# A change to a kernel

A Trainium2 kernel in raw Bass. Each change is traced through the code before it is run; then its result is given, and at the end why.

## The inputs

From the reference program:

~~~python
D_MODEL = 1024
BATCH = 1
SEQ = 1024
DEPTH = 1
DEC_BATCH = 8
DEC_SEQ = 1
PAST_LEN = 8192
PAGE_SIZE = 128
NSA_HEADS = 8
NSA_KV_HEADS = 2
NSA_HPG = NSA_HEADS // NSA_KV_HEADS
HEAD_DIM = 64
NSA_WIDTH = NSA_HEADS * HEAD_DIM
CMP_BLOCK = 32
CMP_STRIDE = 16
CMP_HID = 256
SEL_BLOCK = 64
SEL_TOPN = 16
WINDOW = 512
Q_BLOCK = 64
MLSTM_HEADS = 4
MLSTM_DK = 128
MLSTM_DV = 128
MLSTM_WIDTH = MLSTM_HEADS * MLSTM_DV
MLSTM_CHUNK = 64
FFN_HIDDEN = ((8 * D_MODEL + 3 * 256 - 1) // (3 * 256)) * 256
REL_BUCKETS = 32
REL_MAX_DIST = 1024
N_KV_GROUPS = 6
OFF_QA = 0
OFF_KVA = OFF_QA + NSA_WIDTH
OFF_GA = OFF_KVA + N_KV_GROUPS * NSA_KV_HEADS * HEAD_DIM
OFF_QB = OFF_GA + 3 * NSA_HEADS
OFF_KB = OFF_QB + MLSTM_HEADS * MLSTM_DK
OFF_VB = OFF_KB + MLSTM_HEADS * MLSTM_DK
OFF_IFB = OFF_VB + MLSTM_WIDTH
OFF_OB = OFF_IFB + 2 * MLSTM_HEADS
OFF_MG = OFF_OB + MLSTM_WIDTH
N_IN = OFF_MG + 2 * D_MODEL
NEG = -1e30
BIG = 1e9
EPS = 1e-6
~~~

The reference program's inputs, by name, type and shape:

~~~text
x_prompt: float32 [1, 1024, 1024]
x_sample: float32 [8, 1, 1024]
c_prompt: float32 [1, 1024]
c_sample: float32 [8, 1024]
cache_nsa_kv: float32 [1, 640, 128, 4, 2, 64]
cache_nsa_win: float32 [1, 8, 512, 2, 2, 64]
state_mlstm_C: float32 [1, 8, 4, 128, 128]
state_mlstm_n: float32 [1, 8, 4, 128]
state_mlstm_m: float32 [1, 8, 4]
page_table: int32 [8, 64]
rel_bias: float32 [32, 8]
w_ada: float32 [1, 1024, 6144]
b_ada: float32 [1, 6144]
norm_mix_g: float32 [1, 1024]
norm_ffn_g: float32 [1, 1024]
w_in: float32 [1, 1024, 5408]
mlstm_gate_b: float32 [1, 8]
cmp_pe: float32 [1, 2, 32, 64]
cmp_w1: float32 [1, 2, 32, 64, 256]
cmp_w2: float32 [1, 2, 256, 64]
mlstm_norm_g: float32 [1, 512]
w_branch_a: float32 [1, 512, 1024]
w_branch_b: float32 [1, 512, 1024]
w_out: float32 [1, 1024, 1024]
w_ffn_in: float32 [1, 1024, 5632]
w_ffn_out: float32 [1, 2816, 1024]
w_ada_final: float32 [1024, 2048]
b_ada_final: float32 [2048]
norm_final_g: float32 [1024]
~~~

## The kernel

This version passes the check below. Parts that the changes do not touch are left out, as marked.

~~~python
from contextlib import ExitStack
import numpy as np
import concourse.bass as bass
from concourse import mybir
F32 = mybir.dt.float32
F32R = mybir.dt.float32r
I32 = mybir.dt.int32
U32 = mybir.dt.uint32
ALU = mybir.AluOpType
ACT = mybir.ActivationFunctionType
AX = mybir.AxisListType
P = 128
D = 1024
T = 1024
# ... lines 15 to 17 left out
NTI = T // P
GT = TT // 3
NG = 3
H = 8
G = 2
HD = 64
# ... lines 24 to 27 left out
STRIDE = 16
NPIECE = PAST // STRIDE
NCMP = NPIECE - 1
NCP = T // STRIDE - 1
# ... lines 32 to 36 left out
MD = 128
# ... lines 38 to 47 left out
NEG = -1e30
FLOOR = -1e20
# ... lines 50 to 52 left out
NFWD = 1152
# ... lines 54 to 56 left out
class Chain:
    def __init__(self, eng, sem, base=0):
        self.eng, self.sem, self.base, self.n, self.per = eng, sem, base, 0, None
    def start(self, i, per):
        self.i, self.per, self.n = i, per, 0
    def step(self, ins):
        ins.then_inc(self.sem, 1)
        self.n += 1
    def link(self, ins):
        self.step(ins)
        if self.per is None:
            self.eng.wait_ge(self.sem, self.base + self.n)
        else:
            self.eng.wait_ge(self.sem, self.i * self.per + self.base + self.n)
    def done(self):
        assert self.per == self.n, (self.per, self.n)
class Core:
    def __init__(self, nc, ins, outs):
        self.nc, self.i, self.o = nc, ins, outs
        self.ctx = ExitStack()
        self.stage_sems = []
    def sem(self, name, start=0):
        s = self.nc.alloc_semaphore(name=name)
        if start:
            self.nc.gpsimd.sem_inc(s, start)
        self.stage_sems.append(s)
        return s
    def lasting_sem(self, name):
        return self.nc.alloc_semaphore(name=name)
# ... lines 86 to 89 left out
    def sb(self, name, shape, dt=F32, ctx=None):
        return (ctx or self.ctx).enter_context(self.nc.sbuf_tensor(name, shape, dt))
    def ps(self, name, shape):
        return self.ctx.enter_context(self.nc.psum_tensor(name, shape, F32))
    def dram(self, name, shape, dt=F32):
        return self.nc.dram_tensor(name, shape, dt).ap()
def shared_buffers(k):
    k.bank = [k.ps(f"bank{n}", [P, 512]) for n in range(8)]
    k.ident = k.sb("ident", [P, P])
# ... lines 99 to 106 left out
    k.sel = k.sb("csel", [P, 9])
    k.biasfwd_d = k.dram("biasfwd_d", (H, NFWD))
# ... lines 109 to 111 left out
    for kv in range(2):
# ... lines 113 to 116 left out
def cache_compress(k):
    nc = k.nc
    NI, NJ = 2 * B, 8
    NK = NI * NJ
    HP = NPIECE // 2
# ... lines 122 to 142 left out
        cT, sel = k.cT, k.sel
# ... lines 144 to 157 left out
        block = ctx.enter_context(nc.Block())
# ... lines 159 to 182 left out
        def _(sp):
            nc.disable_value_cache = True
            sp.dma_start(pt[:, :], k.i["page_table"].rearrange("b n -> (b n)").rearrange("(o n) -> o n", o=1)).then_inc(s_pt, 16)
            sp.wait_ge(s_pt, 16)
            for t in range(NI):
                load_pages(sp, ET.SP, t, s_psp)
            nc.disable_value_cache = False
            sp.wait_ge(s_kst, 16 * NI)
# ... lines 191 to 508 left out
        block = ctx.enter_context(nc.Block())
        @block.sync
        def _(sp):
            for ti in range(NTI):
                if ti >= 3:
                    sp.wait_ge(s_xt, 2 * (ti - 2))
                sp.dma_start(xrow[:, ti % 3], k.i["x_prompt"][0, P * ti:P * ti + P, :]).then_inc(s_x[ti % 3], 16)
                if ti == 0:
                    sp.dma_start(xsrow, k.i["x_sample"].rearrange("b o d -> (b o) d")).then_inc(s_xs, 16)
# ... lines 518 to 533 left out
        def _(dve):
            for f in range(2 * NTI):
                ti, half = f // 2, f % 2
                dve.wait_ge(s_xt, f + 1)
                dve.tensor_copy(xT[:, 4 * half:4 * half + 4, P * ti:P * ti + P],
                                k.bank[f % 4][:, :].rearrange("p (q t) -> p q t", q=4)).then_inc(s_xc, 1)
            dve.wait_ge(s_xt, 2 * NTI + 1)
            dve.tensor_copy(xT[:, :, T:TT], k.bank[4][:, 0:B * DK].rearrange("p (c t) -> p c t", c=DK)).then_inc(s_xc, 1)
def norm(k, tag, src, n, dst, keep=None, load=None, rest=None):
# ... lines 543 to 552 left out
        block = ctx.enter_context(nc.Block())
        if keep is not None:
            @block.sync
            def _(sp):
                sp.dma_start(keep, src[:, :, :]).then_inc(s_keep, 16)
                for g in range(NG):
                    t = slice(GT * g, GT * g + GT)
                    sp.wait_ge(s_rest, DK * (g + 1))
                    sp.dma_start(k.uH_d[:, :, t], dst[:, :, t].bitcast(F32)).then_inc(k.s_ust, 16)
                    sp.dma_start(k.uL_d[:, :, t], rest[:, :, t].bitcast(F32)).then_inc(k.s_ust, 16)
                sp.wait_ge(s_keep, 16)
        if load is not None:
            @block.sync
            def _(sp):
                for g in range(NG):
                    sp.dma_start(src[:, :, GT * g:GT * g + GT], load[:, :, GT * g:GT * g + GT]).then_inc(s_load[g], 16)
# ... lines 569 to 583 left out
            def scale(g):
                w = GT if g < NG - 1 else T - GT * (NG - 1)
                for c in range(DK):
                    f = g * DK + c
                    act.wait_ge(s_mul, f + 1)
                    act.activation(dst[:, c, GT * g:GT * g + w], tmp[:, f % 4, 0:w], ACT.Identity, scale=k.modA[:, n, c, 0:1],
                                   bias=k.modT[:, shift + c, 0:1]).then_inc(s_out, 1)
# ... lines 591 to 615 left out
        def _(pe):
            for g in range(NG):
                for c in range(DK):
                    pe.wait_ge(s_sqd if c % 2 else s_sq, (g * DK + c) // 2 + 1)
                    pe.matmul(k.bank[g][:, 0:GT], k.ones[:, :], sq[:, (g * DK + c) % 4, :],
                              start=(c == 0), stop=(c == DK - 1)).then_inc(s_sum, 1)
# ... lines 622 to 678 left out
    NU = 13
    s_w, s_gb = [k.sem(f"s_mw{j}") for j in range(2)], k.sem("s_gb")
    s_wh, s_wl = k.sem("s_mwh"), k.sem("s_mwl")
    s_fill, s_ev, s_tr, s_trs, s_one = (k.sem(f"s_m{x}") for x in ("fill", "ev", "tr", "trs", "one"))
    s_sm, s_gbb, s_gbs, s_add = (k.sem(f"s_m{x}") for x in ("smst", "gbb", "gbs", "add"))
# ... lines 684 to 692 left out
        block = ctx.enter_context(nc.Block())
# ... lines 694 to 701 left out
            def load(u):
                if u < 12:
                    off = (OFF_QB, OFF_KB, OFF_VB)[u // 4] + P * (u % 4)
                    sp.dma_start(w[:, u % 2], w_v[:, :, off:off + P]).then_inc(s_w[u % 2], 16)
                else:
                    sp.dma_start(w[:, 0, :, 0:24], w_v[:, :, OFF_GA:OFF_QB]).then_inc(s_w[0], 16)
                    sp.dma_start(w[:, 0, :, 24:32], w_v[:, :, OFF_IFB:OFF_OB]).then_inc(s_w[0], 16)
# ... lines 709 to 812 left out
def mlstm_scan(k):
    nc = k.nc
    s_tri, s_chain, s_lf, s_bc, s_e = k.sem("s_tri"), k.sem("s_mchain"), k.sem("s_lf"), k.sem("s_bc"), k.sem("s_me")
    s_diag, s_crow, s_cmrow, s_q, s_S, s_B, s_A, s_swT = (k.sem(f"s_m_{x}") for x in ("diag", "crow", "cm", "q", "S", "B", "A", "swT"))
    s_E, s_w, s_swTs, s_kw, s_QC = (k.sem(f"s_m_{x}") for x in ("E", "w", "swTs", "kw", "QC"))
# ... lines 818 to 822 left out
    NC = T // P
    W = MD + 1
# ... lines 825 to 837 left out
        bc = k.sb("bcum", [P, NC, MH], ctx=ctx)
# ... lines 839 to 849 left out
        mx = k.sb("mx", [P, MH], ctx=ctx)
# ... lines 851 to 861 left out
        PER = 16
        block = ctx.enter_context(nc.Block())
# ... lines 864 to 1087 left out
def mlstm_decode(k):
    nc = k.nc
    W = MD + 1
# ... lines 1091 to 1111 left out
        block = ctx.enter_context(nc.Block())
# ... lines 1113 to 1180 left out
        def _(act):
            act.wait_ge(s_chain, 1)
            act.activation(g1[:, :], g1[:, :], ACT.Exp, scale=-1.0).then_inc(s_e, 1)
            act.wait_ge(s_e, 1)
            act.activation(g1[:, :], g1[:, :], ACT.Ln, bias=1.0).then_inc(s_e, 1)
            act.wait_ge(s_chain, 7)
            act.activation(ein[:, :, :], ein[:, :, :], ACT.Exp).then_inc(s_e, 1)
            act.wait_ge(s_chain, 19)
            act.activation(t1[:, :, :], t1[:, :, :], ACT.Sqrt).then_inc(s_rt, 1)
# ... lines 1190 to 1216 left out
def nsa_project(k):
    nc = k.nc
    w_v = k.i["w_in"][0].rearrange("(k p) n -> p k n", p=P)
    NU = 10
    s_w, s_wh, s_wl = [k.sem(f"s_n_w{j}") for j in range(2)], k.sem("s_n_wh"), k.sem("s_n_wl")
    s_fill, s_ev, s_tr, s_trs, s_out = (k.sem(f"s_n_{x}") for x in ("fill", "ev", "tr", "trs", "out"))
    s_gate, s_qs, s_u = k.sem("s_n_gate"), k.sem("s_n_qs"), [k.sem(f"s_n_u{g}") for g in range(NG)]
    with ExitStack() as ctx:
# ... lines 1225 to 1228 left out
        w = k.sb("nw", [P, 2, DK, P], ctx=ctx)
        wH = k.sb("nwH", [P, 2, DK, P], F32R, ctx=ctx)
        wL = k.sb("nwL", [P, 2, DK, P], F32R, ctx=ctx)
        block = ctx.enter_context(nc.Block())
        turned = [(n, ti) for n in range(2) for ti in range(NTI + 1)]
        @block.sync
        def _(sp):
            def load(u):
                if u < 4:
                    for g in range(G):
                        sp.dma_start(w[:, u % 2, :, HD * g:HD * g + HD], w_v[:, :, 256 * g + HD * u:256 * g + HD * u + HD]).then_inc(s_w[u % 2], 16)
                else:
                    off = OFF_KVA + P * (u - 4)
                    sp.dma_start(w[:, u % 2], w_v[:, :, off:off + P]).then_inc(s_w[u % 2], 32)
# ... lines 1243 to 1252 left out
            win = k.o["win_sample"][0].rearrange("b w v g d -> b w (v g d)")
# ... lines 1254 to 1256 left out
            kv = k.o["kv_prompt"][0, 0].rearrange("(c p) v g d -> p c (v g d)", p=P)
# ... lines 1258 to 1264 left out
        def _(pe):
            def turn(r):
                half, ti = turned[r]
                m = P if ti < NTI else B
                if r >= 4:
                    pe.wait_ge(s_trs, r - 3)
                for n in range(3):
                    mm = pe.transpose(k.bank[4 + r % 4][0:m, P * n:P * n + P], kvT[:, 3 * half + n, P * ti:P * ti + m], k.ident[:, :])
                mm.then_inc(s_tr, 1)
# ... lines 1274 to 1294 left out
        def _(act):
            def round_w(u):
# ... lines 1297 to 1299 left out
                act.activation(wH[:, u % 2], w[:, u % 2], ACT.Copy).then_inc(s_wh, 1)
            round_w(0)
            act.activation(k.small[:, :, 0:24], k.small[:, :, 0:24], ACT.Sigmoid).then_inc(s_gate, 1)
            round_w(1)
            for u in range(NU):
                for g in range(NG):
                    t = slice(GT * g, GT * g + GT)
                    act.wait_ge(s_fill, NG * u + g + 1)
                    act.activation(k.qT[:, u, t] if u < 4 else kvT[:, u - 4, t], k.bank[(NG * u + g) % 4][:, 0:GT], ACT.Copy,
                                   scale=float(HD) ** -0.5 if u < 4 else 1.0).then_inc(s_ev, 1)
# ... lines 1310 to 1312 left out
            act.activation(k.ksT[:, :], kvT[:, 2, 0:T], ACT.Copy).then_inc(s_qs, 1)
            act.activation(k.kwT[:, :], kvT[:, 4, 0:T], ACT.Copy).then_inc(s_qs, 1)
        @block.vector
        def _(dve):
            for u in range(NU):
                dve.wait_ge(s_wh, u + 1)
                dve.tensor_tensor(wL[:, u % 2], w[:, u % 2], wH[:, u % 2], ALU.subtract).then_inc(s_wl, 1)
                if u == 4:
                    dve.wait_ge(s_ev, 4 * NG)
                    dve.tensor_copy(k.qTs[:, :, :], k.qT[:, :, T:TT]).then_inc(s_qs, 1)
            for r, (half, ti) in enumerate(turned):
                m = P if ti < NTI else B
                dst = k.kv[:, ti, 384 * half:384 * half + 384] if ti < NTI else kv_s[:, 384 * half:384 * half + 384]
                dve.wait_ge(s_tr, r + 1)
                dve.tensor_copy(dst, k.bank[4 + r % 4][0:m, 0:384]).then_inc(s_trs, 1)
def prompt_compress(k):
    nc = k.nc
    NPP = T // STRIDE
    s_raw, s_w1, s_w2, s_pe = k.sem("s_pr_raw"), k.sem("s_pr_w1"), k.sem("s_pr_w2"), k.sem("s_pr_pe")
    s_tr, s_xt, s_hid, s_gelu, s_out, s_outs, s_zero = (k.sem(f"s_pr_{x}") for x in ("tr", "xt", "hid", "gelu", "o", "os", "z"))
    with ExitStack() as ctx:
        w1 = k.sb("pw1", [P, 2, 2, 8, CH], ctx=ctx)
        w2 = k.sb("pw2", [P, 2, 2, HD], ctx=ctx)
        perow = k.sb("pperow", [32, P], ctx=ctx)
        turned = k.sb("pturned", [NPP, G, STRIDE, HD], ctx=ctx)
        xt = k.sb("pxt", [P, 2, 8, G, NPP], ctx=ctx)
        hid = k.sb("phid", [P, 2, 2, G, NPP], ctx=ctx)
        block = ctx.enter_context(nc.Block())
        @block.sync
        def _(sp):
            load_cmp_weights(k, sp, w1, w2, perow, (s_w1, s_w2, s_pe))
            src = k.o["kv_prompt"][0, 0].rearrange("(n s) v g d -> n s v g d", s=STRIDE)
            for kv in range(2):
                if kv:
# ... lines 1347 to 1352 stand in the diff
            pool.memset(hid[:, :, :, :, NCP:NPP], 0.0).then_inc(s_zero, 1)
        @block.tensor
        def _(pe):
            for f in range(4):
                kv, half = f // 2, f % 2
                pe.wait_ge(s_raw, 32 * (kv + 1))
                for q in range(4):
                    for g in range(G):
                        s2 = 2 * (4 * half + q)
                        mm = pe.transpose(k.bank[f][:, NPP * (2 * q + g):NPP * (2 * q + g) + NPP],
                                          turned[:, g, s2:s2 + 2, :].rearrange("p s d -> p (s d)"), k.ident[0:NPP, 0:NPP])
# ... lines 1364 to 1367 left out
            for kv in range(2):
                for c in range(2):
                    for j in range(16):
                        mm = pe.matmul(k.bank[4 + 2 * kv + c][:, 0:2 * NCP], w1[:, kv, j // 8, j % 8, P * c:P * c + P],
                                       xt[:, kv, j % 8, :, j // 8:j // 8 + NCP], start=(j == 0), stop=(j == 15))
                    mm.then_inc(s_hid, 1)
            for kv in range(2):
                pe.wait_ge(s_gelu, 2 * kv + 2)
                for g in range(G):
                    for c in range(2):
# ... lines 1378 to 1380 left out
                        else:
                            mm = pe.matmul(k.bank[1][0:NPP, HD * g:HD * g + HD], hid[:, 1, c, g, :], w2[:, 1, c, :],
# ... lines 1383 to 1385 left out
        def _(dve):
            for f in range(4):
                kv, half = f // 2, f % 2
                dve.wait_ge(s_tr, f + 1)
                dve.tensor_copy(xt[:, kv, 4 * half:4 * half + 4].rearrange("p q g n -> p (q g n)"), k.bank[f][:, :]).then_inc(s_xt, 1)
            dve.wait_ge(s_out, 1)
            dve.tensor_copy(k.kcpT[:, :], k.bank[0][:, 0:NPP]).then_inc(s_outs, 1)
            dve.wait_ge(s_out, 2)
            dve.tensor_copy(k.vcp[:, :], k.bank[1][0:NPP, 0:P]).then_inc(s_outs, 1)
        @block.scalar
        def _(act):
            act.wait_ge(s_zero, 1)
            for kv in range(2):
                for c in range(2):
# ... lines 1400 to 1656 stand in the diff
    NSELK = TOPN * SEL
    RING = 3
    NEAR = PAST // SEL - 13
    s_q0, s_qp, s_win, s_pt, s_gt = (k.sem(f"s_da_{x}") for x in ("q0", "qp", "win", "pt", "gt"))
    s_const, s_kT, s_kTs, s_sc, s_ch = (k.sem(f"s_da_{x}") for x in ("const", "kT", "kTs", "sc", "ch"))
    s_nm, s_exp, s_p, s_imp, s_ix, s_tb, s_idx, s_rows = (k.sem(f"s_da_{x}") for x in ("nm", "exp", "p", "imp", "ix", "tb", "idx", "rows"))
    s_bias, s_y, s_oh, s_scl = (k.sem(f"s_da_{x}") for x in ("bias", "y", "oh", "scl"))
    s_z = k.sem("s_da_z")
    s_ga = [k.sem(f"s_da_ga{j}") for j in range(RING)]
    s_blk = [k.sem(f"s_da_blk{j}") for j in range(RING)]
    s_sT, s_sTs, s_vs, s_ssc, s_pT, s_pTs, s_o, s_od = (k.sem(f"s_da_{x}") for x in ("sT", "sTs", "vs", "ssc", "pT", "pTs", "o", "od"))
# ... lines 1668 to 1670 left out
    with ExitStack() as ctx:
        qp = k.sb("qpad", [P, 8 * 72], ctx=ctx)
        win = k.sb("dwin", [P, B, 4, 256], ctx=ctx)
        wT = k.sb("dwT", [P, 2, WIN], ctx=ctx)
        S = k.sb("dS", [64, 2 * 512 + NSELK], ctx=ctx)
        mx = k.sb("dmx", [64, 4], ctx=ctx)
        nm = k.sb("dnm", [64, 4], ctx=ctx)
        ls = k.sb("dls", [64, 4], ctx=ctx)
# ... lines 1679 to 1702 left out
        far = k.sb("dfar", [112, 2], ctx=ctx)
# ... lines 1704 to 1709 left out
        block = ctx.enter_context(nc.Block())
        @block.sync
        def _(sp):
# ... lines 1713 to 1718 left out
            for n in range(14):
                sp.dma_start(near[H * n:H * n + H, :], k.biasrev_d[0:H, SEL * (NEAR + n):SEL * (NEAR + n + 1)]).then_inc(s_bias, 16)
                sp.dma_start(far[H * n:H * n + H, :], k.biasrev_d[0:H, 0:2]).then_inc(s_bias, 16)
            new = k.o["kv_sample"][0].rearrange("b o v g d -> b (o v g d)")
            sp.wait_ge(s_z, 1)
            for bg in range(BG):
# ... lines 1725 to 1732 left out
                at = nc.values_load_multi_w_load_instructions(
# ... lines 1734 to 1741 left out
        def _(pool):
# ... lines 1743 to 1748 left out
            pool.affine_select(out=gsel[:, :], in_=gsel[:, :], compare_op=ALU.is_ge, fill=0.0, base=0,
                               pattern=[[-4, BG]], channel_multiplier=1).then_inc(s_const, 1)
# ... lines 1751 to 2017 left out
        mm = pe.matmul(out, a[x], b[y], start=start and n == 0, stop=stop and n == 2)
# ... lines 2019 to 2038 left out
        block = ctx.enter_context(nc.Block())
# ... lines 2040 to 2166 left out
        block = ctx.enter_context(nc.Block())
# ... lines 2168 to 2230 left out
        def _(act):
            for c in range(DK):
                act.activation(uH[:, c], u[:, c], ACT.Copy).then_inc(s_h, 1)
        @block.vector
        def _(dve):
            for c in range(DK):
                dve.wait_ge(s_h, c + 1)
                dve.tensor_tensor(uL[:, c], u[:, c], uH[:, c], ALU.subtract).then_inc(s_l, 1)
            dve.wait_ge(s_l, DK)
# ... lines 2240 to 2259 left out
        sl = k.sb("fsl", [P, 2, GT], ctx=ctx)
        hm = k.sb("fhm", [P, 2, GT], ctx=ctx)
        tmp = k.sb("ftmp", [P, B], ctx=ctx)
        block = ctx.enter_context(nc.Block())
# ... lines 2264 to 2364 left out
def store_y(k, yT):
    nc = k.nc
    s_t, s_c, s_o = k.sem("s_y_t"), k.sem("s_y_c"), [k.sem(f"s_y_o{j}") for j in range(2)]
    with ExitStack() as ctx:
        yr = k.sb("yr", [P, 2, D], ctx=ctx)
        block = ctx.enter_context(nc.Block())
# ... lines 2371 to 2381 left out
        def _(dve):
            for f in range(2 * (NTI + 1)):
                ti, half = f // 2, f % 2
                m = P if ti < NTI else B
                dve.wait_ge(s_t, f + 1)
                if ti >= 2 and half == 0:
                    dve.wait_ge(s_o[ti % 2], 16 * (ti // 2))
                dve.tensor_copy(yr[0:m, ti % 2, 512 * half:512 * half + 512], k.bank[f % 4][0:m, :]).then_inc(s_c, 1)
        @block.sync
        def _(sp):
            for ti in range(NTI + 1):
                sp.wait_ge(s_c, 2 * ti + 2)
                if ti < NTI:
                    sp.dma_start(k.o["y_prompt"][0, P * ti:P * ti + P, :], yr[:, ti % 2, :]).then_inc(s_o[ti % 2], 16)
                else:
                    sp.dma_start(k.o["y_sample"].rearrange("b o d -> (b o) d"), yr[0:B, ti % 2, :]).then_inc(s_o[ti % 2], 16)
            sp.wait_ge(s_o[0], 16 * 5)
            sp.wait_ge(s_o[1], 16 * 4)
def build(nc, ins, outs):
    k = Core(nc, ins, outs)
    with k.ctx:
# ... lines 2403 to 2408 left out
        with ExitStack() as actx:
            k.hbT = k.sb("hbT", [P, MH, TT], ctx=actx)
            k.small = k.sb("small", [P, NTI, 32], ctx=actx)
            k.small_s = k.sb("small_s", [B, 32], ctx=actx)
            k.qTs = k.sb("qTs", [P, 4, B], ctx=actx)
            with ExitStack() as ctx:
# ... lines 2415 to 2420 left out
                with ExitStack() as uctx:
                    k.s_ust = k.lasting_sem("s_ust")
# ... lines 2423 to 2434 left out
                mlstm_decode(k)
                k.stage_done()
            k.oaT = k.sb("oaT", [P, 4, TT], ctx=actx)
            with ExitStack() as dctx:
                k.qT = k.sb("qT", [P, 4, TT], ctx=dctx)
                k.kv = k.sb("kv", [P, NTI, 768], ctx=dctx)
                k.ksT = k.sb("ksT", [P, T], ctx=dctx)
                k.kwT = k.sb("kwT", [P, T], ctx=dctx)
                k.kcpT = k.sb("kcpT", [P, T // STRIDE], ctx=dctx)
# ... lines 2444 to 2449 stand in the diff
                k.stage_done()
            with ExitStack() as dctx:
                k.kcT = k.sb("kcT", [P, B, NPIECE], ctx=dctx)
                k.vc = k.sb("vc", [P, B, 4, P], ctx=dctx)
                decode_attention(k)
                k.stage_done()
            mixT = k.sb("mixT", [P, DK, TT], ctx=actx)
            merge(k, mixT)
            k.stage_done()
# ... lines 2459 to 2487 left out
def kernel(**inputs):
# ... lines 2489 to 2493 left out
    arrays, ins, outs = {}, {}, {}
    for name in _INS:
        a = _np.ascontiguousarray(inputs[name])
        arrays[f"in_{name}"] = a
        ins[name] = nc.dram_tensor(f"in_{name}", a.shape, _mybir.dt.from_np(a.dtype), kind="ExternalInput").ap()
    for name, shape in _OUTS:
        outs[name] = nc.dram_tensor(f"out_{name}", shape, F32, kind="ExternalOutput").ap()
# ... lines 2501 to 2503 left out
~~~

## The check

Each version is built for the chip and then run in the instruction-level simulator with its race detector on. The run must end, and the outputs must be finite and agree with the reference within bounds. A version can fail by a data race, a semaphore race, a deadlock, NaN or inf, wrong values, a read of memory that it has not written, or a refusal by the build. The simulator fills memory that was never written with NaN and refuses most reads of bytes that still belong to an earlier tile. The race detector takes semaphore waits and drains, with what follows from them, as order. Queue order serves between TensorE's matmuls and transposes, except in the row-tile case below; on another engine it does not order a compute instruction's write after an earlier compute instruction's read, whatever the distance. It also counts as data races, when nothing orders them, two engines on one PSUM bank and 32-partition quadrant, reads included; two matmuls from different row tiles of one tiling mode into one bank and quadrant; and two Pool instructions in which different Q7 cores both read or both write the same 16 partitions, the cores being counted from each operand's start partition. A wait on an engine's compute instruction covers its earlier compute instructions. Most reads of SBUF or PSUM bytes last written under another tensor's name are refused, padding included.

## Change 1, to the kernel above

~~~diff
--- before.py
+++ after.py
@@ -1347,6 +1347,7 @@
                     sp.wait_ge(s_tr, 2)
                 for g in range(G):
                     sp.dma_start(turned[:, g], src[:, :, kv, g, :]).then_inc(s_raw, 16)
+            load_strips(k, sp)
             sp.wait_ge(s_pe, 16)
         @block.gpsimd
         def _(pool):
@@ -1400,257 +1401,278 @@
                     act.wait_ge(s_hid, 2 * kv + c + 1)
                     act.activation(hid[:, kv, c, :, 0:NCP], k.bank[4 + 2 * kv + c][:, 0:2 * NCP].rearrange("p (g n) -> p g n", g=G),
                                    ACT.Gelu_apprx_tanh, bias=k.peb[:, kv, c:c + 1]).then_inc(s_gelu, 1)
+def load_strips(k, sp):
+    for j in range(4):
+        for g in range(G):
+            sp.dma_start(k.strip[:, j, g, :], bass.AP(k.biasfwd_d.tensor, (j + 4 * g) * NFWD, [[1, P], [1, T]])).then_inc(k.s_strip[j], 16)
 def prompt_attention(k):
     nc = k.nc
     assert T // SEL <= TOPN
-    s_strip = [k.sem(f"s_pa_strip{g}") for g in range(G)]
-    s_q, s_wf, s_sc, s_nm, s_ch = (k.sem(f"s_pa_{x}") for x in ("q", "wf", "sc", "nm", "ch"))
-    s_add, s_exp, s_T, s_pta, s_ptd, s_pv, s_o = (k.sem(f"s_pa_{x}", start=1) for x in ("add", "exp", "T", "pta", "ptd", "pv", "o"))
-    s_oT, s_oTs, s_mz = (k.sem(f"s_pa_{x}") for x in ("oT", "oTs", "mz"))
-    NU = G * NTI
-    units = [(g, ti) for g in range(G) for ti in range(NTI)]
-    GATE = (1, 2, 0)
-    WOFF, COFF, SW = T, T + 5 * P, T + 5 * P + 64
-    def ptiles(ti):
-        sel = [(P * s, P) for s in range(ti + 1)]
-        nw = min(ti + 1, 5)
-        win = [(WOFF + P * s, P) for s in range(5 - nw, 5)]
-        return sel, win, [(COFF, min(8 * ti + 7, NCP))]
-    fills = []
-    for u, (g, ti) in enumerate(units):
-        n = sum(len(x) for x in ptiles(ti))
-        a = m = 0
-        while a < n:
-            w = min(4, n - a) - (n - a == 5)
-            fills.append((u, a, w, m))
-            a, m = a + w, m + 1
-    NFA = sum(1 for f in fills if f[3] % 2 == 0)
-    NFD = len(fills) - NFA
-    def copied(upto, odd):
-        return sum(1 for f in fills[:upto] if f[3] % 2 == odd)
+    s_wf, s_sc, s_add, s_nmr, s_nm, s_exp = (k.sem(f"s_pa_{x}") for x in ("wf", "sc", "add", "nmr", "nm", "exp"))
+    s_r, s_rg, s_scl, s_T, s_pta, s_ptd, s_pv, s_o, s_mz = (k.sem(f"s_pa_{x}") for x in ("r", "rg", "scl", "T", "pta", "ptd", "pv", "o", "mz"))
+    units = [(ti, j) for ti in range(NTI) for j in range(4)]
+    NU = len(units)
+    SW = T + 5 * P + 64
+    SLOTS = 3
+    def keys(ti):
+        return P * (ti + 1), P * min(ti + 1, 5), min(8 * ti + 7, NCP)
+    def columns(ti):
+        ns, nw, _ = keys(ti)
+        return 0, ns, ns + nw
+    def chunks(ti):
+        ns, nw, nn = keys(ti)
+        c_sel, c_win, c_cmp = columns(ti)
+        pieces = [("sel", a, min(512, ns - a)) for a in range(0, ns, 512)]
+        if ti >= 4:
+            pieces.append(("far", 0, P))
+        pieces.append(("cmp", 0, nn))
+        pieces.append(("win", nw - min(nw, 512), min(nw, 512)))
+        out, room = [], 0
+        for p in pieces:
+            if p[2] > room:
+                out.append([])
+                room = 512
+            out[-1].append((*p, 512 - room))
+            room -= p[2]
+        return out
+    def fills(ti):
+        ns, nw, _ = keys(ti)
+        tiles = [(t, g) for t in range((ns + nw) // P) for g in range(G)]
+        last = (ns + nw) // P
+        return [tiles[a:a + 4] for a in range(0, len(tiles), 4)] + [[(last, g) for g in range(G)]]
+    first_chunk = [sum(len(chunks(ti)) for ti, _ in units[:u]) for u in range(NU + 1)]
+    first_fill = [sum(len(fills(ti)) for ti, _ in units[:u]) for u in range(NU + 1)]
+    adds = [sum(G * len(c) for ti, _ in units[:u] for c in chunks(ti)) for u in range(NU + 1)]
+    chunk_adds = [0]
+    for ti, _ in units:
+        for c in chunks(ti):
+            chunk_adds.append(chunk_adds[-1] + G * len(c))
+    def by_act(upto):
+        return (upto + 1) // 2
+    def by_dve(upto):
+        return upto // 2
+    def steps(u):
+        return len(chunks(units[u + 2][0])) if u + 2 < NU else 1
+    def share(n, u, c):
+        parts = max(steps(u) - 1, 1)
+        return range(n * (c - steps(u) + parts) // parts, n * (c + 1 - steps(u) + parts) // parts) if c >= steps(u) - parts else range(0)
+    def early(u, c):
+        parts = max(steps(u) - 1, 1)
+        return range(6 * c // parts, 6 * (c + 1) // parts) if c < parts else range(0)
     with ExitStack() as ctx:
-        strip = k.sb("strip", [P, G, T], ctx=ctx)
-        wf = k.sb("wfirst", [P, G, P], ctx=ctx)
-        qh = k.sb("qh", [P, T], ctx=ctx)
-        S = k.sb("Sp", [P, 2, SW], ctx=ctx)
-        E = k.sb("Ep", [P, 2, SW], ctx=ctx)
-        PT = k.sb("PTp", [P, 2, 14, P], ctx=ctx)
-        mxp = k.sb("mxp", [P, 3, 2], ctx=ctx)
-        mx3 = k.sb("mx3", [P, 3], ctx=ctx)
-        nm = k.sb("nm", [P, 2, 3], ctx=ctx)
-        ls = k.sb("ls", [P, 4, 3], ctx=ctx)
-        rr = k.sb("rr", [P, 3], ctx=ctx)
-        ob = k.sb("ob", [P, 3, HD], ctx=ctx)
-        oA = k.sb("oA", [P, NTI, 4, G, HD], ctx=ctx)
+        strip = k.strip
+        wf = k.sb("wfirst", [P, 4, G, P], ctx=ctx)
+        S = k.sb("Sp", [P, SLOTS, G, SW], ctx=ctx)
+        PT = k.sb("PTp", [P, 2, 14, G, P], ctx=ctx)
+        mxp = k.sb("mxp", [P, 2, G, 3, 2], ctx=ctx)
+        mx = k.sb("mxr", [P, 2, G, 3], ctx=ctx)
+        nm = k.sb("nm", [P, 2, G, 3], ctx=ctx)
+        ls = k.sb("ls", [P, 2, G, 3], ctx=ctx)
+        rr = k.sb("rr", [P, 2, G, 3], ctx=ctx)
+        rg = k.sb("rg", [P, 2, G, 3], ctx=ctx)
         block = ctx.enter_context(nc.Block())
-        @block.sync
-        def _(sp):
-            def load(i, g):
-                h_off = (i + 4 * g) * NFWD
-                src = bass.AP(k.biasfwd_d.tensor, h_off, [[1, P], [1, T]])
-                sp.dma_start(strip[:, g, :], src).then_inc(s_strip[g], 16)
-            load(0, 0)
-            load(0, 1)
-            with sp.Fori(1, 4) as i:
-                for g in range(G):
-                    sp.wait_ge(s_add, i * NU + (NTI * (g + 1) - NU + 1))
-                    load(i, g)
         @block.gpsimd
         def _(pool):
-            def prepare(i, g):
-                half = slice(HD * g, HD * g + HD)
-                if i:
-                    pool.wait_ge(s_sc, i * NU + (NTI * (g + 1) - NU))
-                if i or g:
-                    pool.wait_ge(s_wf, i * G + g)
-                if i:
-                    pool.tensor_copy(qh[half, :], k.qT[half, i, 0:T]).then_inc(s_q, 1)
-                pool.wait_ge(s_q, i * G + (g + 1))
-                pool.wait_ge(s_strip[g], i * 16 + 16)
-                pool.affine_select(out=wf[:, g, :], in_=strip[:, g, 5 * P - 1:4 * P - 1:-1], compare_op=ALU.is_ge, fill=NEG,
-                                   base=-1, pattern=[[1, P]], channel_multiplier=-1).then_inc(s_wf, 1)
-            for i in range(4):
-                prepare(i, 0)
-                prepare(i, 1)
+            def first_columns(j):
+                pool.wait_ge(k.s_strip[j], 32)
+                for g in range(G):
+                    pool.affine_select(out=wf[:, j, g, :], in_=strip[:, j, g, 5 * P - 1:4 * P - 1:-1], compare_op=ALU.is_ge, fill=NEG,
+                                       base=-1, pattern=[[1, P]], channel_multiplier=-1).then_inc(s_wf, 1)
+            def scale(u):
+                ti, j = units[u]
+                ns, nw, nn = keys(ti)
+                pool.wait_ge(s_r, 2 * u + 2)
+                pool.tensor_tensor(rg[:, u % 2], rr[:, u % 2], k.small[:, ti, 0:24].rearrange("p (g j b) -> p g j b", g=G, j=4)[:, :, j, :],
+                                   ALU.mult).then_inc(s_rg, 1)
+                pool.wait_ge(s_rg, u + 1)
+                c_sel, c_win, c_cmp = columns(ti)
+                for br, col, w in ((1, c_sel, ns), (2, c_win, nw), (0, c_cmp, nn)):
+                    for g in range(G):
+                        e = S[:, u % SLOTS, g, col:col + w]
+                        pool.tensor_scalar(e, e, rg[:, u % 2, g, br:br + 1], None, ALU.mult).then_inc(s_scl, 1)
+            for j in range(4):
+                first_columns(j)
+            for u in range(NU):
+                scale(u)
         @block.tensor
         def _(pe):
-            def scores(i, u):
-                g, ti = units[u]
-                half = slice(HD * g, HD * g + HD)
-                q = qh[half, P * ti:P * ti + P]
+            def scores(u, c):
+                ti, j = units[u]
+                n = first_chunk[u] + c
                 if ti == 0:
-                    pe.wait_ge(s_q, i * G + (g + 1))
-                pe.wait_ge(s_add, i * NU + (u + 1))
-                n = P * (ti + 1)
-                for a in range(0, n, 512):
-                    pe.matmul(k.bank[a // 512][:, 0:min(512, n - a)], q, k.ksT[half, a:min(a + 512, n)], start=True, stop=True)
-                if ti >= 4:
-                    pe.matmul(k.bank[2][:, 0:P], q, k.kwT[half, P * (ti - 4):P * (ti - 3)], start=True, stop=True)
-                lo = P * max(ti - 3, 0)
-                pe.matmul(k.bank[3][:, 0:n - lo], q, k.kwT[half, lo:n], start=True, stop=True)
-                nn = min(8 * ti + 7, NCP)
-                pe.matmul(k.bank[2][:, P:P + nn], q, k.kcpT[half, 0:nn], start=True, stop=True).then_inc(s_sc, 1)
-            def turn(i, u):
-                g, ti = units[u]
-                tiles = [t for x in ptiles(ti) for t in x]
-                pe.wait_ge(s_exp, i * NU + (u + 2))
-                for n, (uu, a, w, m) in enumerate(fills):
-                    if uu != u:
-                        continue
-                    if m == 3:
-                        pe.wait_ge(s_pta, i * NFA + (copied(n - 2, 0) + 1))
-                    elif m == 0:
-                        pe.wait_ge(s_pta, i * NFA + (copied(n, 0) + 1))
-                        pe.wait_ge(s_ptd, i * NFD + (copied(n, 1) + 1))
-                    for q in range(w):
-                        col, kk = tiles[a + q]
-                        mm = pe.transpose(k.bank[4 + m % 3][0:kk, P * q:P * q + P], E[:, u % 2, col:col + kk], k.ident[:, :])
-                    mm.then_inc(s_T, 1)
-            def products(i, u):
-                g, ti = units[u]
-                n = max(m for m, f in enumerate(fills) if f[0] == u) + 1
-                pe.wait_ge(s_pta, i * NFA + (copied(n, 0) + 1))
-                pe.wait_ge(s_ptd, i * NFD + (copied(n, 1) + 1))
-                pe.wait_ge(s_o, i * NU + (u + 1))
-                t = 0
-                for br, tl in enumerate(ptiles(ti)):
-                    for m in range(len(tl)):
-                        if br == 0:
-                            v = k.kv[:, m, 384 + HD * g:384 + HD * g + HD]
-                        elif br == 1:
-                            v = k.kv[:, ti + 1 - len(tl) + m, 640 + HD * g:640 + HD * g + HD]
+                    pe.wait_ge(s_mz, 1)
+                if n >= 2:
+                    pe.wait_ge(s_add, chunk_adds[n - 1])
+                for kind, lo, w, at in chunks(ti)[c]:
+                    for g in range(G):
+                        half = slice(HD * g, HD * g + HD)
+                        src = {"sel": k.ksT, "cmp": k.kcpT}.get(kind, k.kwT)
+                        a = lo + (P * max(ti - 4, 0) if kind in ("far", "win") else 0)
+                        mm = pe.matmul(k.bank[2 * (n % 2) + g][:, at:at + w], k.qT[half, j, P * ti:P * ti + P], src[half, a:a + w],
+                                       start=True, stop=True)
+                mm.then_inc(s_sc, 1)
+            def turn(u, f):
+                ti, j = units[u]
+                n = first_fill[u] + f
+                ns, nw, nn = keys(ti)
+                t = fills(ti)[f][-1][0]
+                pe.wait_ge(s_scl, 6 * u + (2 if t <= ti else 4 if P * t < ns + nw else 6))
+                if n >= 3:
+                    if (n - 3) % 2 == 0:
+                        pe.wait_ge(s_pta, by_act(n - 2))
+                    else:
+                        pe.wait_ge(s_ptd, by_dve(n - 2))
+                for q, (t, g) in enumerate(fills(ti)[f]):
+                    w = P if P * t < ns + nw else nn
+                    mm = pe.transpose(k.bank[4 + n % 3][0:w, P * q:P * q + P], S[:, u % SLOTS, g, P * t:P * t + w], k.ident[:, :])
+                mm.then_inc(s_T, 1)
+            def products(u):
+                ti, j = units[u]
+                ns, nw, nn = keys(ti)
+                pe.wait_ge(s_pta, by_act(first_fill[u + 1]))
+                pe.wait_ge(s_ptd, by_dve(first_fill[u + 1]))
+                if u >= 2:
+                    pe.wait_ge(s_o, u - 1)
+                n = (ns + nw) // P + 1
+                for t in range(n):
+                    for g in range(G):
+                        d = slice(HD * g, HD * g + HD)
+                        if t <= ti:
+                            v, w = k.kv[:, t, 384 + HD * g:384 + HD * g + HD], P
+                        elif t < n - 1:
+                            v, w = k.kv[:, max(ti - 4, 0) + t - (ti + 1), 640 + HD * g:640 + HD * g + HD], P
                         else:
-                            v = k.vcp[0:tl[0][1], HD * g:HD * g + HD]
-                        mm = pe.matmul(k.bank[7][:, HD * GATE[br]:HD * GATE[br] + HD], PT[0:tl[m][1], u % 2, t, :], v,
-                                       start=(m == 0), stop=(m == len(tl) - 1))
-                        t += 1
+                            v, w = k.vcp[0:nn, d], nn
+                        mm = pe.matmul(k.bank[7][d, P * (u % 2):P * (u % 2) + P], v, PT[0:w, u % 2, t, g, :], start=(t == 0), stop=(t == n - 1))
                 mm.then_inc(s_pv, 1)
-            with pe.Fori(0, 4) as i:
-                scores(i, 0)
-                for u in range(NU):
-                    if u + 1 < NU:
-                        scores(i, u + 1)
-                    turn(i, u)
-                    if u:
-                        products(i, u - 1)
-                products(i, NU - 1)
-            pe.wait_ge(s_o, 4 * NU + 1)
-            for ti in range(NTI):
-                if ti >= 4:
-                    pe.wait_ge(s_oTs, ti - 3)
-                for j in range(4):
-                    mm = pe.transpose(k.bank[ti % 4][:, P * j:P * j + P], oA[:, ti, j].rearrange("p g d -> p (g d)"), k.ident[:, :])
-                mm.then_inc(s_oT, 1)
-        def copies(eng, i, u, odd, sem):
-            for n, (uu, a, w, m) in enumerate(fills):
-                if uu != u or m % 2 != odd:
-                    continue
-                g, ti = units[u]
-                eng.wait_ge(s_T, i * len(fills) + (n + 2))
-                if m < 2:
-                    eng.wait_ge(s_pv, i * NU + (max(u - 1, 0) + 1))
-                tiles = [t for x in ptiles(ti) for t in x]
-                full = [x for x in tiles[a:a + w] if x[1] == P]
-                parts = []
-                if full:
-                    parts.append((PT[:, u % 2, a:a + len(full), :], k.bank[4 + m % 3][:, 0:P * len(full)].rearrange("p (q t) -> p q t", t=P)))
-                if len(full) < w:
-                    kk = tiles[a + w - 1][1]
-                    parts.append((PT[0:kk, u % 2, a + w - 1, :], k.bank[4 + m % 3][0:kk, P * (w - 1):P * w]))
-                for dst, src in parts:
-                    ins = eng.tensor_copy(dst, src) if odd else eng.activation(dst, src, ACT.Copy)
-                ins.then_inc(sem, 1)
+            for u in range(2):
+                for c in range(len(chunks(units[u][0]))):
+                    scores(u, c)
+            for u in range(NU):
+                for c in range(steps(u)):
+                    if u + 2 < NU:
+                        scores(u + 2, c)
+                    if c == 0 and u:
+                        products(u - 1)
+                    for f in share(len(fills(units[u][0])), u, c):
+                        turn(u, f)
+            products(NU - 1)
+        def copy(eng, u, f):
+            ti, j = units[u]
+            n = first_fill[u] + f
+            tiles = fills(ti)[f]
+            nn = keys(ti)[2]
+            w = P if P * tiles[0][0] < sum(keys(ti)[0:2]) else nn
+            a, m = tiles[0][0], len(tiles) // G
+            eng.wait_ge(s_T, n + 1)
+            if u >= 2 and f < 2:
+                eng.wait_ge(s_pv, u - 1)
+            dst = PT[0:w, u % 2, a:a + m].rearrange("p t g q -> p (t g q)")
+            src = k.bank[4 + n % 3][0:w, 0:P * G * m]
+            return dst, src
         @block.vector
         def _(dve):
-            ch = Chain(dve, s_ch)
-            PER = 6 * NU
-            def addmax(i, u):
-                g, ti = units[u]
-                if ti == 0:
-                    dve.wait_ge(s_strip[g], i * 16 + 16)
-                    dve.wait_ge(s_wf, i * G + (g + 1))
+            def addmax(u, c):
+                ti, j = units[u]
+                n = first_chunk[u] + c
+                if c == 0:
+                    if ti == 0:
+                        dve.wait_ge(k.s_strip[j], 32)
+                    if ti == 4 and j == 0:
+                        dve.wait_ge(s_wf, 4 * G)
+                    if u >= SLOTS:
+                        dve.wait_ge(s_T, first_fill[u - 2])
+                    if u >= 2:
+                        dve.wait_ge(s_nmr, u - 1)
+                dve.wait_ge(s_sc, n + 1)
+                c_sel, c_win, c_cmp = columns(ti)
+                x0 = P * ti + P - 1
+                for kind, lo, w, at in chunks(ti)[c]:
+                    for g in range(G):
+                        if kind == "sel":
+                            br, slot, col, top = 1, lo // 512, c_sel + lo, x0 - lo
+                        elif kind == "win":
+                            br, slot, col, top = 2, 0, c_win + lo, w - 1
+                        elif kind == "far":
+                            br, slot, col = 2, 1, c_win
+                        else:
+                            br, slot, col = 0, 0, c_cmp
+                        if kind == "far":
+                            bias = wf[:, j, g, :]
+                        elif kind == "cmp":
+                            x, step = P * ti + 96, STRIDE
+                            bias = strip[:, j, g, x:(x - step * w if x >= step * w else None):-step]
+                        else:
+                            bias = strip[:, j, g, top:(top - w if top >= w else None):-1]
+                        dve.tensor_tensor_reduce(S[:, u % SLOTS, g, col:col + w], k.bank[2 * (n % 2) + g][:, at:at + w], bias, 1.0, NEG,
+                                                 ALU.add, ALU.max, mxp[:, u % 2, g, br, slot:slot + 1]).then_inc(s_add, 1)
+            def bounds(u):
+                dve.wait_ge(s_add, adds[u + 1])
+                dve.tensor_reduce(mx[:, u % 2], mxp[:, u % 2], AX.X, ALU.max).then_inc(s_nmr, 1)
+                dve.wait_ge(s_nmr, u + 1)
                 if u >= 2:
-                    dve.wait_ge(s_exp, i * NU + u)
-                else:
-                    dve.wait_ge(s_exp, i * NU + 1)
-                dve.wait_ge(s_sc, i * NU + (u + 1))
-                nn = min(8 * ti + 7, NCP)
-                dve.tensor_tensor(S[:, u % 2, COFF:COFF + nn], k.bank[2][:, P:P + nn], strip[:, g, P * ti + 96:(P * ti + 96 - STRIDE * nn if P * ti + 96 >= STRIDE * nn else None):-STRIDE],
-                                  ALU.add).then_inc(s_mz, 1)
-                n = P * (ti + 1)
-                parts = []
-                x0 = P * ti + P - 1
-                for a in range(0, n, 512):
-                    w = min(512, n - a)
-                    lo = x0 - a - w
-                    parts.append((0, a // 512, a, w, a // 512, 0, strip[:, g, x0 - a:lo if lo >= 0 else None:-1]))
-                lo = P * max(ti - 3, 0)
-                w = n - lo
-                parts.append((1, 0, WOFF + 5 * P - w, w, 3, 0, strip[:, g, w - 1::-1]))
-                if ti >= 4:
-                    parts.append((1, 1, WOFF, P, 2, 0, wf[:, g, :]))
-                for m, (br, sl, col, w, bank, bc, bias) in enumerate(parts):
-                    dve.tensor_tensor_reduce(S[:, u % 2, col:col + w], k.bank[bank][:, bc:bc + w], bias, 1.0, NEG,
-                                             ALU.add, ALU.max, mxp[:, br, sl:sl + 1]).then_inc(s_add if m == len(parts) - 1 else s_mz, 1)
-            mz = [sum(4 if t >= 4 else 2 for _, t in units[:u + 1]) for u in range(NU)]
-            def bounds(i, u):
-                g, ti = units[u]
-                dve.wait_ge(s_mz, i * mz[-1] + (mz[u] + 1))
-                dve.wait_ge(s_add, i * NU + (u + 2))
-                ch.step(dve.tensor_reduce(mx3[:, 0:2], mxp[:, 0:2, 0:2 if ti >= 4 else 1], AX.X, ALU.max))
-                ch.link(dve.tensor_reduce(mx3[:, 2:3], S[:, u % 2, COFF:COFF + min(8 * ti + 7, NCP)], AX.X, ALU.max))
-                dve.tensor_scalar(nm[:, u % 2, :], mx3[:, :], FLOOR, -1.0, ALU.max, ALU.mult).then_inc(s_nm, 1)
-            def output(i, u):
-                g, ti = units[u]
-                ch.link(dve.tensor_scalar(rr[:, :], ls[:, u % 4, :], 1e-30, None, ALU.max))
-                ch.link(dve.reciprocal(rr[:, :], rr[:, :]))
-                ch.link(dve.tensor_tensor(rr[:, :], rr[:, :], k.small[:, ti, bass.ds(i * 3 + 12 * g, 3)], ALU.mult))
-                dve.wait_ge(s_pv, i * NU + (u + 2))
-                ch.link(dve.tensor_tensor(ob[:, :, :], k.bank[7][:, 0:3 * HD].rearrange("p (b d) -> p b d", b=3),
-                                          rr[:, :].unsqueeze(2).to_broadcast([P, 3, HD]), ALU.mult))
-                dve.tensor_reduce(oA[:, ti, bass.ds(i, 1), g, :].rearrange("p o d -> p (o d)"), ob[:, :, :].rearrange("p b d -> p d b"),
-                                  AX.X, ALU.add).then_inc(s_o, 1)
-                dve.wait_ge(s_o, i * NU + (u + 2))
-            dve.memset(mxp[:, :, :], NEG).then_inc(s_mz, 1)
+                    dve.wait_ge(s_exp, u - 1)
+                dve.tensor_scalar(nm[:, u % 2], mx[:, u % 2], FLOOR, -1.0, ALU.max, ALU.mult).then_inc(s_nm, 1)
+            def inverse(u):
+                dve.wait_ge(s_exp, u + 1)
+                if u >= 2:
+                    dve.wait_ge(s_rg, u - 1)
+                dve.tensor_scalar(rr[:, u % 2], ls[:, u % 2], 1e-30, None, ALU.max).then_inc(s_r, 1)
+                dve.wait_ge(s_r, 2 * u + 1)
+                dve.reciprocal(rr[:, u % 2], rr[:, u % 2]).then_inc(s_r, 1)
+            def output(u):
+                ti, j = units[u]
+                dve.wait_ge(s_pv, u + 1)
+                dve.tensor_copy(k.oaT[:, j, P * ti:P * ti + P], k.bank[7][:, P * (u % 2):P * (u % 2) + P]).then_inc(s_o, 1)
+            dve.memset(mxp[:, :, :, :, :], NEG).then_inc(s_mz, 1)
             dve.wait_ge(s_mz, 1)
-            with dve.Fori(0, 4) as i:
-                ch.start(i, 6 * NU)
-                addmax(i, 0)
-                bounds(i, 0)
-                for u in range(NU):
-                    if u + 1 < NU:
-                        addmax(i, u + 1)
-                        bounds(i, u + 1)
-                    copies(dve, i, u, 1, s_ptd)
-                    if u:
-                        output(i, u - 1)
-                output(i, NU - 1)
-                ch.done()
-            for ti in range(NTI):
-                dve.wait_ge(s_oT, ti + 1)
-                dve.tensor_copy(k.oaT[:, :, P * ti:P * ti + P], k.bank[ti % 4][:, :].rearrange("p (j t) -> p j t", j=4)).then_inc(s_oTs, 1)
+            for u in range(2):
+                for c in range(len(chunks(units[u][0]))):
+                    addmax(u, c)
+                bounds(u)
+            inverse(0)
+            for u in range(NU):
+                for c in range(steps(u)):
+                    if u + 2 < NU:
+                        addmax(u + 2, c)
+                    for f in share(len(fills(units[u][0])), u, c):
+                        if (first_fill[u] + f) % 2:
+                            dst, src = copy(dve, u, f)
+                            dve.tensor_copy(dst, src).then_inc(s_ptd, 1)
+                if u + 2 < NU:
+                    bounds(u + 2)
+                if u + 1 < NU:
+                    inverse(u + 1)
+                if u:
+                    output(u - 1)
+            output(NU - 1)
+            dve.wait_ge(s_o, NU)
         @block.scalar
         def _(act):
-            def exps(i, u):
-                g, ti = units[u]
-                act.wait_ge(s_nm, i * NU + (u + 1))
-                act.wait_ge(s_T, i * len(fills) + (sum(1 for f in fills if f[0] < u - 1) + 1))
-                act.wait_ge(s_o, i * NU + (max(u - 3, 0) + 1))
-                nn = min(8 * ti + 7, NCP)
-                nw = P * min(ti + 1, 5)
-                for br, (col, w) in enumerate(((0, P * (ti + 1)), (WOFF + 5 * P - nw, nw), (COFF, nn))):
-                    ins = act.activation(E[:, u % 2, col:col + w], S[:, u % 2, col:col + w], ACT.Exp,
-                                         bias=nm[:, u % 2, br:br + 1], accum_out=ls[:, u % 4, GATE[br]:GATE[br] + 1])
-                ins.then_inc(s_exp, 1)
-            for g in range(G):
-                half = slice(HD * g, HD * g + HD)
-                act.activation(qh[half, :], k.qT[half, 0, 0:T], ACT.Copy).then_inc(s_q, 1)
-            with act.Fori(0, 4) as i:
-                exps(i, 0)
-                for u in range(NU):
-                    copies(act, i, u, 0, s_pta)
+            def exps(u, n):
+                ti, j = units[u]
+                ns, nw, nn = keys(ti)
+                c_sel, c_win, c_cmp = columns(ti)
+                g, (br, col, w) = n // 3, ((1, c_sel, ns), (2, c_win, nw), (0, c_cmp, nn))[n % 3]
+                if n == 0:
+                    act.wait_ge(s_nm, u + 1)
+                    if u >= 2:
+                        act.wait_ge(s_r, 2 * (u - 2) + 1)
+                e = S[:, u % SLOTS, g, col:col + w]
+                ins = act.activation(e, e, ACT.Exp, bias=nm[:, u % 2, g, br:br + 1], accum_out=ls[:, u % 2, g, br:br + 1])
+                if n == 5:
+                    ins.then_inc(s_exp, 1)
+            for n in range(6):
+                exps(0, n)
+            for u in range(NU):
+                for c in range(steps(u)):
                     if u + 1 < NU:
-                        exps(i, u + 1)
+                        for n in early(u, c):
+                            exps(u + 1, n)
+                    for f in share(len(fills(units[u][0])), u, c):
+                        if (first_fill[u] + f) % 2 == 0:
+                            dst, src = copy(act, u, f)
+                            act.activation(dst, src, ACT.Copy).then_inc(s_pta, 1)
 def decode_attention(k):
     nc = k.nc
     BG = B * G
@@ -2444,6 +2466,8 @@
                 k.vcp = k.sb("vcp", [T // STRIDE, P], ctx=dctx)
                 nsa_project(k)
                 k.stage_done()
+                k.strip = k.sb("strip", [P, 4, G, T], ctx=dctx)
+                k.s_strip = [k.lasting_sem(f"s_strip{j}") for j in range(4)]
                 prompt_compress(k)
                 k.stage_done()
                 prompt_attention(k)
~~~

### Trace

1. The hunks, in order.
   - `prompt_compress`, SP queue: `load_strips(k, sp)` is added before the last `s_pe` wait.
   - New `load_strips`: eight DMAs into `k.strip[:, j, g, :]`, 16 each on `k.s_strip[j]`.
   - `prompt_attention` semaphores and helpers: the head loop is unrolled, so a unit is now `(ti, j)`, NU = 32, and both groups g are handled in each unit. New `keys`, `columns`, `chunks`, `fills`, `share` and `early`.
   - Buffers: `S` has 3 slots, `PT` 2, and `mxp`, `mx`, `nm`, `ls`, `rr`, `rg` 2 each.
   - Pool: `first_columns` for `wf`; `scale(u)` multiplies S in place, with `s_rg` and `s_scl`.
   - PE: scores go to banks 0 to 3, transposes to banks 4 to 6, products to bank 7 at columns `P * (u % 2)`.
   - DVE: `addmax`, `bounds`, `inverse`, odd copies, and `output` from bank 7 to `k.oaT`.
   - ACT: exponentials in place on S, and even copies.
   - `build`: `k.strip` and four lasting semaphores are made before `prompt_compress`.

2. Strip load. Every j gets 2 × 16 = 32, and readers wait `k.s_strip[j], 32`, which is the full count of both DMAs. The highest element read is offset 7·1152 + 127 + 1023 = 9214, and `biasfwd_d` holds 8·1152 = 9216 elements. The stage that writes `biasfwd_d` is in lines left out. `strip` stays allocated through `prompt_attention`, so a DMA that lands late still has its own buffer.

3. Space. S takes 3·2·1728·4 = 41472 bytes, PT 28672, strip 32768, wf 4096. The visible residents (qT, kv, ksT, kwT, kcpT, vcp, hbT, oaT, small) add about 84 KB. That is about 191 KB against roughly 212 KB usable; the rest of the shared buffers is left out, so no exact total can be formed.

4. Score banks. Chunk n writes `k.bank[2 * (n % 2) + g]`. The wait is `chunk_adds[n - 1]`, which counts the adds of chunks 0 to n-2. For n = 2 that is `chunk_adds[1]` = 6 (three pieces, two groups, for ti = 0), so the bank's previous readers are finished. Do row tiles 0:64 and 64:128 meet in one bank? No: g chooses the bank, and each g has one row half.

5. Chunk widths. ti = 0: 128 + 7 + 128 = 263, one chunk. ti = 7: sel 512, sel 512, then far 128 + cmp 63 in one, then win 512, which makes four. None exceeds a bank. Columns in S end at 1024 + 640 + 63, inside 1728.

6. S slot reuse. `addmax(u)` waits `s_T, first_fill[u - 2]`, all transposes up to unit u-3, the last user of slot u % 3. Those transposes waited for the Pool scalings, which waited through `s_r` and `s_exp` for the exponentials. Closed.

7. Statistics. `mxp` rewritten by `addmax(u)` waits `s_nmr, u - 1`. `mx` is rewritten by `bounds(u)`: was its reader in `bounds(u-2)` finished? `inverse(u-2)`, earlier on DVE, waits `s_exp, u-1`, and those exponentials waited `s_nm, u-1`, raised by that reader. Closed. `nm` waits `s_exp, u-1`. `ls` waits `s_r, 2(u-2)+1`. `rr` waits `s_rg, u-1`. For `rg[u % 2]`, scalings of u-2 still reading it are covered: `inverse(u)` follows `addmax(u+1)`, which waited for all transposes of u-2, and each unit's last one waited `s_scl` 6. Unused `mxp` slots stay NEG, because ti only grows.

8. Transposes and PT. Fill n uses bank 4 + n % 3 and waits for the copier of fill n-3, by its parity. PT has 14 tiles at ti = 7 (8 + 5 + 1). Copies with f < 2 wait `s_pv, u-1`; two consecutive fills fall to ACT and DVE once each, and every unit has at least two fills (ti = 0: 1 + 1). Closed.

9. Bank 7. PE: `mm = pe.matmul(k.bank[7][d, P * (u % 2):...` with `if u >= 2: pe.wait_ge(s_o, u - 1)`. DVE: `dve.wait_ge(s_pv, u + 1)`, then a copy from `k.bank[7][:, P * (u % 2):...]`. The column halves alternate, but columns 0:128 and 128:256 are one 2 KiB bank. The Trainium skill's PSUM page says two engines on one bank and quadrant collide even at disjoint columns. Is `output(u-1)` ordered against `products(u)`?
   - Take u = 1. `products(1)` has no `s_o` wait. It waits for the copies of unit 1 (`first_fill[2]` = 4, so `s_pta` 2 and `s_ptd` 2).
   - DVE's trip u = 1 runs addmax(3), the unit 1 copy, bounds(3), inverse(2), then `output(0)`. The copy precedes `output(0)`, so its increment proves nothing about it.
   - PE reaches `products(1)` in trip 2 after `scores(4, 0)`: n = 4, wait `chunk_adds[3]`, satisfied by addmax(2) in DVE trip 0, before `output(0)` too.

10. Could another path order them? PE's transposes of unit 1 waited `s_scl`, which leads to `inverse(1)` in DVE trip 0. ACT's copies of unit 1 lead back to `s_T` and to `bounds(2)` at the latest, also trip 0. No path contains `output(0)`. In the other direction `output(0)` waits only `s_pv, 1`, which is `products(0)`. So both orders are open.

11. A middle unit, u = 16. `products(16)` waits `s_o, 15`, outputs 0 to 14. `output(15)` stands at the end of DVE trip 16, after the unit 16 copies and addmax(18). `scores(19, 0)` needs only up to the second-last chunk of unit 18. Unordered again. Last: `products(31)` waits `s_o, 30`, while `output(30)` comes after the unit 31 copies. Unordered again. The read spans all 128 partitions and the write covers both 64-partition halves, so quadrants are shared.

12. Accumulation in bank 7. `start` for g = 0 and g = 1 clears bits in different quadrants. Clearing the other column half's bits harms nothing, since that half's group has ended and its data stays. The values would be right without the collision.

13. Deadlock. `products(u-1)` is issued in PE trip u before the turns of u and needs copies from trip u-1; `output(u-1)` at DVE's trip end needs only it. Score chunk c of u+2 needs adds two chunks back. `exps(u+1)` needs `bounds(u+1)` from DVE trip u-1. No cycle appears.

14. Weighing. Space, slot reuse and statistics show no fault. The alternating halves of bank 7 were given a two-unit semaphore distance although they share one bank, so DVE's read of unit u-1 and PE's writes of unit u are unordered from u = 1 onward. The forecast is a data race report for a PSUM bank conflict in `prompt_attention`.

Verdict before the run: it fails with a data race (chance of passing: 4 in 100).

### Result

The version failed with a data race.

~~~text
PsumBankConflict: PSUM bank conflict (core 0): DVE READ(bank7) and the earlier PE WRITE(bank7) both use PSUM bank 7, partitions 0-31, and nothing orders them: the earlier instruction is PE instruction #6067 and engine DVE is only synchronized with PE instructions through #6060.
Prior Instruction I-20727 :  PE Matmult out=[dt.float32@bank7_set+128:[[512, 64], [1, 128]]] in=[dt.float32@PTp_set+3840:[[7168, 128], [1, 128]], dt.float32@kv_set+640:[[6144, 128], [1, 64]]] start_tensor_calc=False stop_tensor_calc=False tile_size=(128, 64) tile_position=(0, 0) 
Current Instruction I-22695 : DVE TensorCopy wait:S[s_pa_pv]>=1 out=[dt.float32@oaT_set:[[4128, 128], [1, 128]]] in=[dt.float32@bank7_set:[[512, 128], [1, 128]]]  update:S[s_pa_o]++1
~~~

## Trying a fix

Step 9 found this fault. Bank 7 at column 128 is written by unit 1's PE Matmult #6067, while output(0), waiting s_pa_pv>=1, reads column 0. DVE is synchronized only through PE #6060, and `s_o, u - 1` gives products(1) no wait.

~~~diff
--- before.py
+++ after.py
@@ -1532,6 +1532,6 @@
                 pe.wait_ge(s_pta, by_act(first_fill[u + 1]))
                 pe.wait_ge(s_ptd, by_dve(first_fill[u + 1]))
-                if u >= 2:
-                    pe.wait_ge(s_o, u - 1)
+                if u:
+                    pe.wait_ge(s_o, u)
                 n = (ns + nw) // P + 1
                 for t in range(n):
~~~

`products(u)` now starts after `output(u - 1)`, and that output waits for `products(u - 1)`, so bank 7 alternates between PE and DVE. The new risk is a deadlock: `output(u - 1)` ends DVE trip u and needs scores, turns and products from PE trip u, while `products(u)` stands in PE trip u + 1 or after the loop. No cycle follows. Counts end at s_o 31 for unit 31. Some risk remains of a second fault that the first one hid. Chance of passing: 90 in 100.

The patched version passed the check.

The pass confirms that one wait for the previous unit's output orders bank 7 and that no deadlock follows; the patched version was not run on a chip. This cures the fault with no more order than one bank needs. It gives up the overlap of `products(u)` with `output(u - 1)`, so the column halves no longer buy anything. No other place needs mending: banks 0 to 6 already wait for their previous readers.

## Why change 1 failed

The deciding rule is in the message and in the Trainium skill's PSUM page: two engines on one bank and quadrant conflict whatever the columns, unless something orders them. Before the change `products` waited `s_o, i * NU + (u + 1)` with `s_o` started at 1, which already covered the previous unit's output.

By that page a chip is harmed when the two accesses coincide: colliding reads mostly return wrong data and the run ends with status 1004 (not run).

The trace in hindsight. The forecast of the trace was right. Steps 9 to 11 decided it, and their recounts hold.

One false spot is in step 7: "`inverse(u)` follows `addmax(u+1)`". For u = 31 there is no `addmax(32)`. There the DVE copies of unit 30 close it: their `s_T` waits exceed `first_fill[30]`, so all transposes of unit 29, and its `s_scl` waits, lie behind them.

Steps 2 and 3 leaned on left-out lines. The pass of the patched version settles space, statistics and deadlock for the simulator.

To carry over. When two engines use buffers that differ only in their columns within one PSUM bank, check that their accesses in each shared quadrant are ordered across buffers too, reads included, because a two-unit wait distance is enough by itself only if the buffers differ in bank or quadrant.
